# A change to a kernel

A Trainium2 kernel in Tile for eight cores. Each change is traced through the code before it is run; then its result is given, and at the end why.

## The inputs

From the reference program:

~~~python
D_MODEL = 1024
BATCH = 1
SEQ = 512
DEPTH = 2
GRID_W = 64
CTX_LEN = 256
MIX_W = D_MODEL
N_MIXERS = 4
GROUP_W = MIX_W // N_MIXERS
HEAD_DIM = 64
A_HEADS = GROUP_W // HEAD_DIM
A_KV_HEADS = A_HEADS // 2
A_WINDOW = 128
A_BLOCK = 128
B_CHUNK = 128
B_GROUPS = 4
B_GROUP_W = GROUP_W // B_GROUPS
C_POOLS = (2, 4, 8, 16)
C_GROUP_W = GROUP_W // len(C_POOLS)
D_HEADS = GROUP_W // HEAD_DIM
D_WIN_ROWS = 8
D_WIN_COLS = 16
FF_DIM = ((8 * D_MODEL + 3 * 256 - 1) // (3 * 256)) * 256
ROPE_BASE = 10000.0
NORM_EPS = 1e-6
NEG_INF = -1e30
IN_WIDTHS = (A_HEADS * HEAD_DIM, A_KV_HEADS * HEAD_DIM, A_KV_HEADS * HEAD_DIM,
             GROUP_W, GROUP_W,
             GROUP_W,
             D_HEADS * HEAD_DIM, D_HEADS * HEAD_DIM, D_HEADS * HEAD_DIM)
IN_TOTAL = sum(IN_WIDTHS)
kernel_name = "hymba_style_hybrid_dit_block"
_drawn_inputs = setup_float32
def setup_float32(seed: int = 0) -> dict:
    key = jax.random.key(0)
    ks = jax.random.split(key, 24)
    f32 = jnp.float32
    def nrm(k, shape, s):
        return jax.random.normal(k, shape, f32) * s
    D, L = D_MODEL, DEPTH
    return {
        "x": nrm(ks[0], (BATCH, SEQ, D), 1.0),
        "c": nrm(ks[1], (BATCH, D), 1.0),
        "ctx": nrm(ks[2], (BATCH, CTX_LEN, D), 1.0),
        "c_ctx": nrm(ks[3], (D,), 1.0),
        "w_mod": nrm(ks[4], (L, D, 6 * D), 0.5 * D ** -0.5),
        "b_mod": nrm(ks[5], (L, 6 * D), 0.02),
        "g_mix": 1.0 + nrm(ks[6], (L, D), 0.05),
        "g_ffn": 1.0 + nrm(ks[7], (L, D), 0.05),
        "w_in": nrm(ks[8], (L, D, IN_TOTAL), D ** -0.5),
        "w_out": nrm(ks[9], (L, MIX_W, D), MIX_W ** -0.5),
        "a_q_gain": 1.0 + nrm(ks[10], (L, HEAD_DIM), 0.05),
        "a_k_gain": 1.0 + nrm(ks[11], (L, HEAD_DIM), 0.05),
        "a_sink": nrm(ks[12], (L, A_HEADS), 0.5),
        "b_v_gain": 1.0 + nrm(ks[13], (L, GROUP_W), 0.05),
        "b_w_s": nrm(ks[14], (L, B_GROUPS, B_CHUNK, B_CHUNK), B_CHUNK ** -0.5),
        "b_b_s": 1.0 + nrm(ks[15], (L, B_GROUPS, B_CHUNK), 0.02),
        "c_w_pool": nrm(ks[16], (L, len(C_POOLS), C_GROUP_W, C_GROUP_W), C_GROUP_W ** -0.5),
        "c_scale": 1.0 + nrm(ks[17], (L, GROUP_W), 0.1),
        "d_q_gain": 1.0 + nrm(ks[18], (L, HEAD_DIM), 0.05),
        "d_k_gain": 1.0 + nrm(ks[19], (L, HEAD_DIM), 0.05),
        "d_rpb": nrm(ks[20], (L, D_HEADS, 2 * D_WIN_ROWS - 1, 2 * D_WIN_COLS - 1), 0.1),
        "w_gate": nrm(ks[21], (L, D, FF_DIM), D ** -0.5),
        "w_up": nrm(ks[22], (L, D, FF_DIM), D ** -0.5),
        "w_down": nrm(ks[23], (L, FF_DIM, D), FF_DIM ** -0.5),
    }
def setup_float32(seed=0):
    import zlib
    import numpy as np
    out = dict(_drawn_inputs(seed))
    spreads = {}
    factors = {'ctx': 2.943,
     'g_mix': 3.296,
     'g_ffn': 2.693,
     'a_q_gain': 8.0,
     'a_k_gain': 8.0,
     'a_sink': 8.0,
     'b_v_gain': 7.296,
     'b_b_s': 8.0,
     'c_scale': 3.061,
     'd_q_gain': 8.0,
     'd_k_gain': 8.0,
     'd_rpb': 39.765}
    for name, (base, spread) in spreads.items():
        noise = np.random.default_rng([zlib.crc32(name.encode()), seed]).standard_normal(out[name].shape)
        drawn = base * np.exp(spread * noise) if base else spread * noise
        out[name] = __import__('jax').numpy.asarray(drawn.astype(out[name].dtype))
    for name, factor in factors.items():
        out[name] = (out[name] * factor).astype(out[name].dtype)
    return out
def setup_inputs():
    return {k: jnp.asarray(v).astype(jnp.bfloat16) for k, v in setup_float32(0).items()}
~~~

## The kernel

This version passes the check below. Parts that the changes do not touch are left out, as marked.

~~~python
import numpy as np
import concourse.bass as bass
from concourse import mybir
BF = mybir.dt.bfloat16
F32 = mybir.dt.float32
AF = mybir.ActivationFunctionType
OP = mybir.AluOpType
AXL = mybir.AxisListType
AX = ("core_a", "core_b", "hbm")
GRP = [list(range(8))]
NEG = -1e30
def input_shard_spec():
# ... lines 13 to 25 left out
def _tables():
# ... lines 27 to 63 left out
    t["msk"] = _bf(np.concatenate([mul[:, fl], add[:, fl]], axis=2))
# ... lines 65 to 76 left out
    pc = np.zeros((8, 128, 8), np.float32)
    for r in range(8):
        if r < 4:
            pc[r, :, r] = 1.0
            pc[r, :, 5] = 1.0
        else:
            pc[r, :, 4] = NEG
            pc[r, :, 6] = 1.0
    t["pc"] = pc
    return t
def kernel(tc, ins, outs):
    nc = tc.nc
    T = {k: nc.inline_tensor(v, name="tab_" + k) for k, v in _tables().items()}
    from contextlib import ExitStack
    with ExitStack() as es:
        W = es.enter_context(tc.sbuf_pool(name="W", bufs=1))
        A = es.enter_context(tc.sbuf_pool(name="A", bufs=1))
# ... lines 94 to 96 left out
        PC = es.enter_context(tc.psum_pool(name="PC", bufs=2))
        dram = es.enter_context(tc.tile_pool(name="dram", bufs=1, space=bass.MemoryType.DRAM))
        def big():
            return PB.tile([128, 1024], F32, name="S")
        def sp(dt=F32):
            return PP.tile([128, 512 if dt == F32 else 1024], dt, name="pt")
        def sc(dt=F32):
            return PC.tile([128, 512 if dt == F32 else 1024], dt, name="bc")
        def exch(pairs, mode, stream=None, after=()):
            with ExitStack() as st:
                for t in after:
                    st.enter_context(tc.issue_after(t.ins))
# ... lines 109 to 115 left out
        gate = [None]
        def ld(out, in_, eng=None):
            d = (eng or nc.sync).dma_start(out=out, in_=in_)
            if gate[0] is not None:
                tc.add_manual_dep(d.ins, gate[0].ins.name, SYNC, reason="bulk load behind the exchange")
            return d
        pidS = nc.sync.partition_id()
        pidT = nc.tensor.partition_id()
        pidG = nc.gpsimd.partition_id()
        typ = pidS // 4
        c2 = W.tile([128, 2], BF, name="c2")
        nc.sync.dma_start(out=c2[:, 0:1], in_=ins["c"].rearrange("o d -> d o"))
        nc.scalar.dma_start(out=c2[:, 1:2], in_=ins["c_ctx"][:].rearrange("(d o) -> d o", o=1))
        wm0 = W.tile([128, 6144], BF, name="wm0", tag="wm")
        nc.sync.dma_start(out=wm0[:, 0:2048], in_=ins["w_mod"][0, :, 0:2048])
        cst = W.tile([128, 896], BF, name="cst")
        nc.scalar.dma_start(out=cst[:], in_=T["cst"][:, :])
# ... lines 133 to 135 left out
        nc.scalar.dma_start(out=xsh[0:64, :], in_=ins["x"][0])
        nc.scalar.dma_start(out=xsh[64:96, :], in_=ins["ctx"][0])
        vecr = W.tile([128, 128], BF, name="vecr")
        cs2 = W.tile([128, 2, 512], F32, name="cs2")
        cosT, sinT = cs2[:, 0, :], cs2[:, 1, :]
        pct = W.tile([128, 8], F32, name="pct")
        band = W.tile([128, 4, 96], BF, name="band")
        msk = W.tile([128, 2, 896], BF, name="msk")
        mulT, addT = msk[:, 0, :], msk[:, 1, :]
        vec2r = W.tile([16, 128], BF, name="vec2r")
        wqkv = [W.tile([128, 8, 192], BF, name=f"wqkv{l}") for l in range(2)]
        wbc = {}
# ... lines 148 to 156 left out
        rT = [W.tile([128, 896], BF, name=f"rT{l}") for l in range(2)]
        skr = W.tile([128, 2, 4], BF, name="skr")
        qoff = pidS * 64 + typ * 1024
        koff = typ * (pidS * 64 + 1280) + (1 - typ) * ((pidS // 2) * 64 + 256)
        voff = typ * (pidS * 64 + 1536) + (1 - typ) * ((pidS // 2) * 64 + 384)
        qoff, koff, voff = [nc.sync.snap(nc.s_assert_within(v, 0, 1984)) for v in (qoff, koff, voff)]
        def load_qkv(l):
            wi = ins["w_in"][l].rearrange("(k p) f -> p k f", p=128)
            ld(wqkv[l][:, :, 0:64], wi[:, :, bass.ds(qoff, 64)])
            ld(wqkv[l][:, :, 64:128], wi[:, :, bass.ds(koff, 64)])
# ... lines 167 to 173 stand in the diff
            nc.vector.memset(rp[:], 0.0)
            nc.gpsimd.dma_start(out=rp[:, :, 48:79], in_=ins["d_rpb"][:, bass.ds(pidG % 4, 1)].rearrange("l h a b -> (h a) l b"))
            nc.gpsimd.dma_start(out=scr[:].rearrange("(l a b) -> a l b", l=2, a=16)[0:15], in_=rp[:])
        def load_rT(l, eng):
            for r2 in range(2):
                o = l * 2048 + (1 - r2) * 128
                src = scr[o:o + 1]
                src = bass.AP(tensor=src.tensor, offset=src.offset, ap=[[1, 64], [128, 14], [1, 64]])
                ld(rT[l][r2 * 64:(r2 + 1) * 64, :].rearrange("p (m c) -> p m c", c=64), src, eng)
        def load_small(l):
            ws = ins["b_w_s"][l]
            ld(wsr[l][0:64], ws[:, bass.ds((pidS % 2) * 64, 64), :].rearrange("g p q -> p g q"))
            ld(wsr[l][64:96], ws[:, bass.ds((pidS % 4) * 32, 32), :].rearrange("g p q -> p g q"))
            ld(bsr[l][:, 0:64], ins["b_b_s"][l][:, bass.ds((pidS % 2) * 64, 64)])
            ld(bsr[l][:, 64:96], ins["b_b_s"][l][:, bass.ds((pidS % 4) * 32, 32)])
            nc.gpsimd.memset(wpool[l][:], 0.0)
            for g2 in range(2):
                ld(wpool[l][g2 * 64:(g2 + 1) * 64, :, g2 * 64:(g2 + 1) * 64],
                   ins["c_w_pool"][l].rearrange("(a b) c d -> b c a d", b=2)[g2])
        def load_out(l):
            wo[l] = W.tile([128, 8, 1024], BF, name=f"wo{l}", tag="wo")
            w = ins["w_out"][l]
            ld(wo[l][:, 4:8, :], w[256:768, :].rearrange("(k p) n -> p k n", p=128))
            for half, base in ((0, 0), (1, 768)):
                v = w[base:base + 256, :].rearrange("(R j p) n -> j R p n", R=4, j=4)
                for j in range(4):
                    ld(wo[l][half * 64:(half + 1) * 64, j, :], v[j])
        def load_gu(l):
            ld(wg[l][:], ins["w_gate"][l].rearrange("(k p) f -> p k f", p=128))
            ld(wu[l][:], ins["w_up"][l].rearrange("(k p) f -> p k f", p=128))
# ... lines 204 to 224 stand in the diff
        nc.vector.memset(one1[:], 1.0)
        epst = W.tile([128, 1], F32, name="epst")
        nc.vector.memset(epst[:], 1e-6)
        act = nc.scalar.activation
        V = nc.vector
        mm = nc.tensor.matmul
        def lnexp():
            return nc.scalar.preload_act_table_set("natural_log_exp_and_others")
        HS = [slice(0, 4), slice(4, 8)]
        last = [None]
# ... lines 235 to 238 left out
        def modulation(l, wm, s0, s1):
            return mod_send(l, mod_mm(wm, s0, s1), s0, s1)
        def mod_mm(wm, s0, s1):
            n = (s1 - s0) * 8
            ps = sc()
# ... lines 244 to 247 left out
        def mod_send(l, ps, s0, s1):
# ... lines 249 to 252 left out
            return mg, send([(mg[:], mp[:], "R p f -> S p R f")], "repeat", stream="m")
        def mod_finish(l, mg, s0, s1):
            n = (s1 - s0) * 8
            md = mod[l][:, s0:s1].rearrange("p s k v -> p (s k v)")
            V.tensor_reduce(md, mg[:].rearrange("p r f -> p f r"), AXL.X, OP.add)
            mv = mod[l][:, s0:s1].rearrange("p s k v -> p (s k) v")
            b = vec[:, l * 48 + s0 * 8:l * 48 + s1 * 8].unsqueeze(2).to_broadcast([128, n, 2])
            V.tensor_add(mv, mv, b)
            for s, gb in ((1, 96), (4, 112)):
                if s0 <= s < s1:
                    v = mod[l][:, s]
                    g = vec[:, gb + l * 8:gb + l * 8 + 8].unsqueeze(2).to_broadcast([128, 8, 2])
                    V.scalar_tensor_tensor(v, v, 1.0, g, OP.add, OP.mult)
        def bc(l, s, v, n, h):
            return mod[l][:, s, 4 * h:4 * h + 4, v].unsqueeze(2).to_broadcast([128, 4, n])
        class Norm:
# ... lines 269 to 281 left out
            def sums(self):
                ps = sc() if self.n == 64 else sp()
                for k in range(8):
                    mm(ps[:, 0:self.n], ones, self.sq[:, k, :], start=k == 0, stop=k == 7)
                act(self.r[:], ps[:, 0:self.n], AF.Ln, bias=epst[:])
                act(self.r[:], self.r[:], AF.Exp, scale=-0.5)
# ... lines 288 to 292 left out
            def fin(self):
                n, v = self.n, self.v
                H = [A.tile([128, 4, 16 + 8 * n], BF, name=f"H{self.tag}{h}") for h in range(2)]
                prs = []
                for h, ks in enumerate(HS):
                    in1 = bc(self.l, self.s_sc, v, n, h) if self.early else self.rb()
                    V.tensor_tensor(self.a[:, ks], self.a[:, ks], in1, OP.mult)
                    V.tensor_tensor(self.hT[:, ks], self.a[:, ks], bc(self.l, self.s_sh, v, n, h), OP.add)
                    if self.pads:
                        nc.gpsimd.memset(H[h][:, :, 0:8], 0.0)
                        nc.gpsimd.memset(H[h][:, :, 8 + 8 * n:16 + 8 * n], 0.0)
                    prs.append((H[h][:, :, 8:8 + 8 * n], self.hT[:, ks, :], "R p k t -> S p k (R t)"))
                tr = send(prs, "repeat", stream="c" if v else None)
                return self.hT, H, tr
        vec2 = W.tile([128, 16], F32, name="vec2")
        def prep_gain(l, d):
            gq = W.tile([128, 1], F32, name=f"gq{l}")
            g2 = W.tile([128, 1], F32, name=f"g2{l}")
            V.tensor_mul(gq[:], vec2[:, 10 + l:11 + l], pct[:, 5:6])
            V.tensor_mul(g2[:], vec2[:, 12 + l:13 + l], pct[:, 6:7])
# ... lines 313 to 317 left out
        def prep_bias(l, d):
            skf = W.tile([128, 1], F32, name=f"skf{l}")
            sk = W.tile([128, 1], BF, name=f"sk{l}")
            t4 = W.tile([128, 4], F32, name=f"t4{l}")
            V.tensor_tensor(t4[:], skr[:, l, :], pct[:, 0:4], OP.mult)
            V.tensor_reduce(skf[:], t4[:], AXL.X, OP.add)
            V.tensor_add(sk[:], skf[:], pct[:, 4:5])
            TT = W.tile([128, 896], BF, name=f"TT{l}")
            V.tensor_tensor(TT[:], rT[l][:], mulT, OP.mult)
            V.tensor_tensor(TT[:], TT[:], addT, OP.add)
            d.update(TT=TT, sk=sk)
        def prep_bc(l, d):
            wsT = W.tile([128, 4, 96], BF, name=f"wsT{l}")
            tp = sc(BF)
            for g in range(4):
                nc.tensor.transpose(tp[:, g * 96:(g + 1) * 96], wsr[l][:, g, :], ident[0:96, 0:96])
            V.tensor_copy(wsT[:].rearrange("p g t -> p (g t)"), tp[:, 0:384])
            bsb = W.tile([128, 2, 96], F32, name=f"bsb{l}")
            ps = sc()
            for gp in range(2):
                mm(ps[:, gp * 96:(gp + 1) * 96], sel[:, gp, :], bsr[l][:], start=True, stop=True)
            V.tensor_copy(bsb[:].rearrange("p g t -> p (g t)"), ps[:, 0:192])
            d.update(wsT=wsT, bsb=bsb)
        class QK:
            def __init__(self, l, H, n, pr, tag):
                self.l, self.H, self.n, self.pr = l, H, n, pr
                self.ss = {}
                Tn = 8 * n
                self.ps = [big(), big()] if n == 64 else [sp()]
                self.sq = A.tile([128, Tn], BF, name=f"qsq{n}")
                self.sd = A.tile([128, Tn], F32, name=f"qsd{n}")
                self.q = A.tile([64, Tn], BF, name=f"qT{tag}")
                self.k = A.tile([64, Tn], BF, name=f"kT{tag}")
                if n == 64:
                    self.qn = A.tile([128, Tn], BF, name="qn")
                    self.t1 = A.tile([128, Tn], F32, name="t1")
            def p(self, i):
                return self.ps[i][:, 0:256]
            def proj(self, i):
                for k in range(8):
                    mm(self.p(i), wqkv[self.l][:, k, 0:128], self.H[k // 4][:, k % 4, 8 + 256 * i:264 + 256 * i], start=k == 0, stop=k == 7)
            def square(self, i):
                c = slice(256 * i, 256 * i + 256)
                act(self.sq[:, c], self.p(i), AF.Square)
                if self.n == 64:
                    nc.scalar.copy(self.qn[:, c], self.p(i))
                    V.scalar_tensor_tensor(self.t1[:, c], self.p(i), self.pr["gq"][:], cosT[:, c], OP.mult, OP.mult)
            def sums(self, i):
                c = slice(256 * i, 256 * i + 256)
                ss = self.ss[i] = sp() if self.n == 64 else self.ps[i]
                mm(ss[:, 256:512], oblk, self.sq[:, c], start=True, stop=True)
                if self.n == 64:
                    mm(ss[:, 0:256], self.pr["rg"][:], self.qn[:, c], start=True, stop=True)
                act(self.sd[:, c], ss[:, 256:512], AF.Ln, bias=epst[:])
                act(self.sd[:, c], self.sd[:, c], AF.Exp, scale=-0.5)
            def rope(self, i):
                c = slice(256 * i, 256 * i + 256)
                t2 = A2.tile([128, 256], F32, name="t2")
                V.tensor_tensor(t2[:], self.ss[i][:, 0:256], sinT[:, c], OP.mult)
                V.tensor_tensor(self.t1[:, c], self.t1[:, c], t2[:], OP.add)
            def fin(self, i):
                c = slice(256 * i, 256 * i + 256)
                if self.n == 64:
                    V.tensor_tensor(self.k[:, c], self.t1[64:128, c], self.sd[64:128, c], OP.mult)
                    V.tensor_tensor(self.q[:, c], self.t1[0:64, c], self.sd[0:64, c], OP.mult)
                else:
# ... lines 384 to 398 stand in the diff
                self.pr, self.q, self.kts, self.vts, self.TT, self.asrc, self.n = pr, q, kts, vts, TT, asrc, n
                self.nk = sum(w for _, w in kts)
                self.rbo = 896 if n == 64 else 384
                self.S_, self.st, self.P, self.pt, self.PT, self.D, self.rb = {}, {}, {}, {}, {}, {}, {}
            def S(self, i, js=None):
                if i not in self.S_:
                    self.S_[i] = big() if self.n == 64 else sc()
                S = self.S_[i]
                o = 0
                for j, (kT, w) in enumerate(self.kts):
                    if js is None or j in js:
                        hasb = self.TT is not None and j == 0
                        if hasb:
                            b0 = 384 - 128 * i
                            mm(S[:, o:o + w], flip, self.TT[:, b0:b0 + w], start=True, stop=False)
                        mm(S[:, o:o + w], self.q[:, i * 128:(i + 1) * 128], kT[:, 0:w], start=not hasb, stop=True)
                    o += w
                if js is None or len(self.kts) - 1 in js:
                    mm(S[:, o:o + 1], ident, self.pr["sk"][:], start=True, stop=True)
            def sm(self, i):
                S, nk = self.S_[i], self.nk
                st = self.st[i] = A2.tile([128, 4], F32, name="st")
                V.tensor_reduce(st[:, 0:1], S[:, 0:nk + 1], AXL.X, OP.max, negate=True)
                P = self.P[i] = A2.tile([128, nk + 1], BF, name=f"P{self.n}")
                act(P[:], S[:, 0:nk + 1], AF.Exp, bias=st[:, 0:1], accum_out=st[:, 1:2])
            def T(self, i):
                nk = self.nk
                nkt = nk // 128
                st, S = self.st[i], self.S_[i]
# ... lines 428 to 430 left out
                pt = sp(BF)
# ... lines 432 to 436 left out
                mm(S[0:64, self.rbo:self.rbo + 128], one1[:], D[:], start=True, stop=True)
# ... lines 438 to 440 left out
                nc.scalar.copy(rb[:], S[0:64, self.rbo:self.rbo + 128])
                nc.scalar.copy(PT[:, hk:nkt], pv[:, hk:nkt])
            def pv(self, i):
                nd = 128 // self.n
                ps = sp()
                for kt, (v, vi) in enumerate(self.vts):
                    mm(ps[0:64, 0:128], v[:, vi, :], self.PT[i][:, kt, :], start=kt == 0, stop=kt == len(self.vts) - 1)
                V.tensor_tensor(self.asrc[:, i * nd:(i + 1) * nd, :], ps[0:64, 0:128].rearrange("p (s t) -> p s t", s=nd),
                                self.rb[i][:].rearrange("p (s t) -> p s t", s=nd), OP.mult)
            def send(self, tag):
                att = A.tile([128, 4, self.n], BF, name=f"att{tag}", tag=f"att{self.n}")
                tr = send([(att[:], self.asrc[:], "R (j p) S t -> S (R p) j t")], "rearrange", stream="c" if self.n == 32 else None)
                return att, tr
        class Mix:
            def __init__(self, l, pr, streams):
                self.l, self.pr, self.streams = l, pr, streams
# ... lines 457 to 460 left out
                self.vps = sc()
                self.ups = sc()
                self.cps, self.cins = {}, {}
            def uv(self, j):
                l = self.l
                hT, H, n = self.streams[j]
                o = self.offs[j]
                dv = 2 if n == 64 else 4
                for k in range(8):
                    mm(self.vps[:, j * 256:j * 256 + 256], H[k // 4][:, k % 4, bass.ds((pidT // dv) * 128 + 8, 128)],
                       wbc[l][:, k, 256:512], start=k == 0, stop=k == 7)
                for m in range(2):
                    for k in range(8):
                        mm(self.ups[:, m * 96 + o:m * 96 + o + n], wbc[l][:, k, m * 128:(m + 1) * 128], hT[:, k, :], start=k == 0, stop=k == 7)
            def gelu(self):
                ns, Wd = len(self.streams), self.Wd
                act(self.gv[:, 0:ns], self.vps[:].rearrange("p (a b) -> p a b", a=2)[:, 0:ns], AF.Gelu_apprx_tanh)
                act(self.u[:, :, 0:Wd], self.ups[:, 0:192].rearrange("p (m t) -> p m t", m=2)[:, :, 0:Wd], AF.Gelu_apprx_tanh)
                lnexp()
            def c(self, j):
                hT, H, n = self.streams[j]
                w = n + 16
                cps = sc()
                for k in range(8):
                    mm(cps[0:w, 0:256], H[k // 4][:, k % 4, bass.ds(pidT * n, w)], wbc[self.l][:, k, 512:768], start=k == 0, stop=k == 7)
                self.cps[j] = cps
# ... lines 487 to 493 stand in the diff
                for j in range(len(self.streams)):
                    bs = A.tile([128, 6], F32, name=f"bst{j}")
                    V.bn_stats(bs[:], self.gv[:, j])
                    mv = A.tile([128, 4], F32, name=f"bmv{j}")
                    V.bn_aggr(mv[:, 0:2], bs[:])
                    act(mv[:, 2:3], mv[:, 1:2], AF.Ln, bias=epst[:])
                    act(mv[:, 3:4], mv[:, 2:3], AF.Exp, scale=-0.5)
                    mvs.append(mv)
                self.mvs = mvs
            def vhat(self):
                for j, mv in enumerate(self.mvs):
                    vh = A.tile([128, 256], BF, name=f"vh{j}")
                    V.tensor_scalar(vh[:], self.gv[:, j], mv[:, 0:1], mv[:, 3:4], OP.subtract, OP.mult)
                    self.vh.append(vh)
            def pool(self):
                l, Wd = self.l, self.Wd
                pps = sc()
                for j, ((hT, H, n), o) in enumerate(zip(self.streams, self.offs)):
                    cin = self.cins[j]
                    for g in range(4):
                        mm(pps[(g % 2) * 64:(g % 2) * 64 + 64, (g // 2) * 96 + o:(g // 2) * 96 + o + n],
                           cin[:, g * 64:(g + 1) * 64], band[0:n + 16, g, o:o + n], start=True, stop=True)
# ... lines 516 to 518 left out
            def z(self):
                l, Wd = self.l, self.Wd
                zps = sc()
                zv = zps[:, 0:192].rearrange("p (m t) -> p m t", m=2)
                for (hT, H, n), o, vh in zip(self.streams, self.offs, self.vh):
                    for g in range(4):
                        mm(zv[(g % 2) * 64:(g % 2) * 64 + 64, g // 2, o:o + n], vh[:, g * 64:(g + 1) * 64],
                           self.pr["wsT"][:, g, o:o + n], start=True, stop=True)
                ops_ = sc()
# ... lines 528 to 533 left out
                for gp in range(2):
                    V.scalar_tensor_tensor(zt[:, gp, 0:Wd], zv[:, gp, 0:Wd], vec2[:, 6 + 2 * l + gp:7 + 2 * l + gp],
                                           self.pr["bsb"][:, gp, 0:Wd], OP.mult, OP.add)
                V.tensor_tensor(mb[:, 0:2, 0:Wd], zt[:, :, 0:Wd], self.u[:, :, 0:Wd], OP.mult)
        class Out:
            def __init__(self, l, mb, o, xt, n, tag):
# ... lines 540 to 542 left out
                self.ps = [(big() if n == 64 else sc())[:, 0:4 * n].rearrange("p (d t) -> p d t", d=4) for _ in range(2)]
# ... lines 544 to 555 left out
                ks = HS[h]
                V.tensor_tensor(self.x1[:, ks], self.ps[h], bc(self.l, 2, self.v, self.n, h), OP.mult)
                V.tensor_tensor(self.x1[:, ks], self.x1[:, ks], self.xt[:, ks], OP.add)
        class FFN:
            def __init__(self, l, H, n, xt, chunks=None):
                self.l, self.H, self.n, self.xt = l, H, n, xt
                self.v = 0 if n == 64 else 1
                self.Tn = 8 * n
                self.av = A.tile([128, 3, self.Tn], BF, name=f"act{n}")
                self.x2 = A.tile([128, 8, n], F32, name="x2x" if n == 64 else "x2c")
                self.chunks = chunks or [[0, 1, 2, 3], [4, 5, 6, 7]]
# ... lines 567 to 578 stand in the diff
                    mm(self.ps[f][0:M, o:o + self.Tn], wt[:, k, f * 128:f * 128 + M], self.H[k // 4][:, k % 4, 8:8 + self.Tn], start=k == 0, stop=k == 7)
            def silu(self, f):
                M = 128 if f < 2 else 96
                ps, Tn = self.ps[f], self.Tn
                if self.n == 64:
                    s = A2.tile([128, Tn], BF, name="sg")
                    act(s[0:M], ps[0:M, 0:Tn], AF.Silu)
                    V.tensor_tensor(self.av[0:M, f, :], ps[0:M, Tn:2 * Tn], s[0:M], OP.mult)
                    return
                t = self.t[f] = A2.tile([128, Tn], F32, name="sgc")
                V.tensor_scalar(t[0:M], ps[0:M, 0:Tn], -1.0, 43.0, OP.mult, OP.min)
                act(t[0:M], t[0:M], AF.Exp)
                act(t[0:M], t[0:M], AF.Ln, bias=1.0)
                act(t[0:M], t[0:M], AF.Exp, scale=-1.0)
            def gate(self, f):
                M = 128 if f < 2 else 96
                ps, Tn, t = self.ps[f], self.Tn, self.t[f]
                V.tensor_tensor(t[0:M], ps[0:M, 0:Tn], t[0:M], OP.mult)
                V.tensor_tensor(self.av[0:M, f, :], ps[0:M, Tn:2 * Tn], t[0:M], OP.mult)
            def down(self, c, d):
                ch = self.chunks[c]
                if d == 0:
                    self.src = A.tile([128, 8, len(ch), self.n], BF, name=f"ds{self.n}{c}", tag=f"ds{self.n}{c}" if c < 2 else "ds320")
                dt = ch[d]
                ps = sp() if self.n == 64 or d % 2 else sc()
# ... lines 604 to 610 stand in the diff
                return send([(dst[:], self.src[:], "R p S d t -> S p R d t")], "rearrange",
                            stream="c" if self.n == 32 else (None, "b", "d")[c])
            def reduce(self, c):
                ch = self.chunks[c]
                n, x2, dc = self.n, self.x2, len(ch)
                ps = big()
                for r in range(8):
                    mm(ps[:, 0:dc * n], ident, self.dst[c][:, r].rearrange("p d t -> p (d t)"), start=r == 0, stop=r == 7)
                for o in range(0, dc, 4):
                    ks = slice(ch[o], ch[o] + min(4, dc))
                    m = ks.stop - ks.start
# ... lines 622 to 628 stand in the diff
        act(cs[:], c2[:], AF.Silu)
        lnexp()
        mg, trm = modulation(0, wm0, 0, 2)
        load_rT(0, nc.gpsimd)
        xT = A.tile([128, 8, 64], F32, name="xT0")
        xTc = A.tile([128, 8, 32], F32, name="xT0c")
        tp = sc(BF)
        for k in range(8):
            nc.tensor.transpose(tp[:, k * 96:(k + 1) * 96], xsh[:, k * 128:(k + 1) * 128], ident[0:96, 0:96])
        tv = tp[:, 0:768].rearrange("p (k t) -> p k t", k=8)
        V.tensor_copy(xT[:], tv[:, :, 0:64])
# ... lines 640 to 645 left out
            ncx.half(h)
        nx.sums()
        ncx.sums()
        tp = sc(BF)
        nc.tensor.transpose(tp[:, 0:128], vecr[:], ident)
        vec = W.tile([128, 128], F32, name="vec")
        V.tensor_copy(vec[:], tp[:, 0:128])
        nx.pre()
        ncx.pre()
        mod_finish(0, mg, 0, 2)
# ... lines 656 to 665 stand in the diff
        ld(band[:].rearrange("p a b -> p (a b)"), T["band"][bass.ds(pidS, 1)].rearrange("o p g f -> (o p) (g f)"))
        load_out(0)
        load_gu(0)
        load_rT(1, nc.sync)
        tp = sc(BF)
        nc.tensor.transpose(tp[:, 0:16], vec2r[:], ident[0:16, 0:16])
        V.tensor_copy(vec2[:], tp[:, 0:16])
        prs = [dict(), dict()]
# ... lines 674 to 694 stand in the diff
            at.T(0)
            at.T(1)
            f[1]()
            at.S(2)
            at.sm(2)
            at.pv(0)
            at.S(3)
            at.sm(3)
            at.pv(1)
            f[2]()
            at.T(2)
            at.T(3)
            f[3]()
# ... lines 708 to 743 stand in the diff
            ld(wm1[:, h * 2048:(h + 1) * 2048], ins["w_mod"][1, :, h * 2048:(h + 1) * 2048])
        gate[0] = tra
        load_dn(0)
        mx.pool()
        mx.z()
        atc.S(0)
        atc.S(1)
        ox = Out(0, mx.mb, 0, xT, 64, "x0")
        ox.mbpart()
        mod_finish(0, later[0], 2, 6)
        atc.sm(0)
        atc.sm(1)
        atc.T(0)
        atc.T(1)
# ... lines 758 to 765 left out
        nx.sums()
        mps = mod_mm(wm1, 0, 6)
        _, H2x, trx = nx.fin()
        mg1, _ = mod_send(1, mps, 0, 6)
        oc = Out(0, mx.mb, 64, xTc, 32, "c0")
        oc.mbpart()
        ncx = Norm(0, oc.x1, 32, 3, 4, "c")
        for h in range(2):
            oc.attpart(attc, h)
            ncx.half(h)
        ncx.sums()
        _, H2c, trc = ncx.fin()
        gate[0] = trc
        load_qkv(1)
        load_uv(1)
# ... lines 781 to 806 stand in the diff
        fx.reduce(0)
        nx.half(0)
        for d in range(4, 8):
            fc.down(0, d)
        fc.a2a(0)
# ... lines 812 to 817 stand in the diff
        load_out(1)
        load_gu(1)
        fc.reduce(0)
        ncx = Norm(1, fc.x2, 32, 0, 1, "c")
        ncx.half(0)
        ncx.half(1)
# ... lines 824 to 849 stand in the diff
        mx.pool()
        mx.z()
        ox = Out(1, mx.mb, 0, fx.x2, 64, "x1")
        ox.mbpart()
        nx = Norm(1, ox.x1, 64, 3, 4, "x")
        for h in range(2):
            ox.attpart(att, h)
            nx.half(h)
# ... lines 858 to 864 stand in the diff
            w = len(ch)
            xb = A2.tile([128, w, 64], BF, name="xb")
            V.tensor_copy(xb[:], fx.x2[:, ch[0]:ch[0] + w])
            tp = sc(BF)
            for k in range(w):
                nc.tensor.transpose(tp[0:64, k * 128:(k + 1) * 128], xb[:, k, :], ident)
            osrc = A2.tile([64, 128 * w], BF, name="osrc")
            V.tensor_copy(osrc[:], tp[0:64, 0:128 * w])
            og = W.tile([64, 8, 128 * w], BF, name=f"og{c}", tag=("wm", "wbc", "wo")[c])
            send([(og[:], osrc[:], "R p f -> S p R f")], "repeat", stream=("o", "p", "q")[c])
            nc.sync.dma_start(out=outs[0][0].rearrange("(r t) d -> t r d", r=8)[:, :, ch[0] * 128:(ch[0] + w) * 128], in_=og[:])
~~~

## The check

Each version is built for the chip and then run in the instruction-level simulator with its race detector on. The run must end, and the outputs must be finite and agree with the reference within bounds. A version can fail by a data race, a semaphore race, a deadlock, NaN or inf, wrong values, a read of memory that it has not written, or a refusal by the build. The simulator fills memory that was never written with NaN and refuses most reads of bytes that still belong to an earlier tile. Tile gives a tile its slot at its first write; tiles of one tag take their slots in the order in which the code first writes them, while other ready work may be reordered; a deadlock over slots is found when the kernel is built.

## Change 1, to the kernel above

~~~diff
--- before.py
+++ after.py
@@ -167,7 +167,8 @@
             ld(wqkv[l][:, :, 128:192], wi[:, :, bass.ds(voff, 64)])
         def load_uv(l):
             wbc[l] = W.tile([128, 8, 768], BF, name=f"wbc{l}", tag="wbc")
-            ld(wbc[l][:, :, 0:512], ins["w_in"][l].rearrange("(k p) f -> p k f", p=128)[:, :, 512:1024])
+            for h in (1, 0):
+                ld(wbc[l][:, :, 256 * h:256 * h + 256], ins["w_in"][l].rearrange("(k p) f -> p k f", p=128)[:, :, 512 + 256 * h:768 + 256 * h])
         def load_c(l):
             ld(wbc[l][:, :, 512:768], ins["w_in"][l].rearrange("(k p) f -> p k f", p=128)[:, :, 1024:1280])
         def load_rpb():
@@ -204,21 +205,11 @@
         def load_dn(l):
             ld(wd[l][:, 0:2, :], ins["w_down"][l][0:256].rearrange("(k p) f -> p k f", p=128))
             ld(wd[l][0:96, 2, :], ins["w_down"][l][256:352])
+        nc.vector.memset(vec2r[:], 0.0)
         load_rpb()
         ld(cs2[:].rearrange("p a b -> p (a b)"), T["cs"][bass.ds(typ, 1)].rearrange("o p f -> (o p) f"))
         ld(vecr[0:96, :], ins["b_mod"].rearrange("l (k p) -> (l k) p", p=128))
         ld(vecr[96:112, :], ins["g_mix"].rearrange("l (k p) -> (l k) p", p=128))
-        ld(vecr[112:128, :], ins["g_ffn"].rearrange("l (k p) -> (l k) p", p=128))
-        nc.vector.memset(vec2r[:], 0.0)
-        ld(vec2r[10:12, 0:64], ins["a_q_gain"][:, :])
-        ld(vec2r[10:12, 64:128], ins["a_k_gain"][:, :])
-        ld(vec2r[12:14, 0:64], ins["d_q_gain"][:, :])
-        ld(vec2r[12:14, 64:128], ins["d_k_gain"][:, :])
-        ld(vec2r[2:6, :], ins["c_scale"].rearrange("l (k p) -> (l k) p", p=128))
-        ld(vec2r[6:10, :], ins["b_v_gain"].rearrange("l (k p) -> (l k) p", p=128))
-        ld(pct[:], T["pc"][bass.ds(pidS, 1)].rearrange("o p f -> (o p) f"))
-        sk_ap = ins["a_sink"][:, :]
-        ld(skr[:], bass.AP(tensor=sk_ap.tensor, offset=sk_ap.offset, ap=[[0, 128], [4, 2], [1, 4]]))
         ENG = mybir.EngineType
         es.enter_context(tc.manual_schedule(engines={ENG.PE, ENG.Activation, ENG.DVE, ENG.SP}))
         one1 = W.tile([128, 64], BF, name="one1")
@@ -384,15 +375,15 @@
                     gq = self.pr["gq"]
                     V.scalar_tensor_tensor(self.k[:, c], self.p(i)[64:128], gq[64:128], self.sd[64:128, c], OP.mult, OP.mult)
                     V.scalar_tensor_tensor(self.q[:, c], self.p(i)[0:64], gq[0:64], self.sd[0:64, c], OP.mult, OP.mult)
-        def v_proj(l, H, n, tag, pool=None):
+        def v_proj(l, H, n, tag, on_act=False):
             nt = 8 * n // 128
-            ps = (pool or sp)()
+            ps = sp()
             for t in range(nt):
                 for k in range(8):
                     mm(ps[:, t * 64:(t + 1) * 64], H[k // 4][:, k % 4, 8 + 128 * t:136 + 128 * t],
                        wqkv[l][:, k, 128:192], start=k == 0, stop=k == 7)
             v = A.tile([128, nt, 64], BF, name=f"v{tag}")
-            V.tensor_copy(v[:].rearrange("p a b -> p (a b)"), ps[:, 0:nt * 64])
+            (nc.scalar.copy if on_act else V.tensor_copy)(v[:].rearrange("p a b -> p (a b)"), ps[:, 0:nt * 64])
             return v
         class Att:
             def __init__(self, pr, q, kts, vts, TT, asrc, n):
@@ -487,7 +478,7 @@
             def cin(self, j):
                 w = self.streams[j][2] + 16
                 cin = self.cins[j] = A.tile([w, 256], BF, name=f"cin{w - 16}")
-                V.tensor_copy(cin[:], self.cps[j][0:w, 0:256])
+                nc.scalar.copy(cin[:], self.cps[j][0:w, 0:256])
             def ln(self):
                 self.vh = []
                 mvs = []
@@ -567,12 +558,10 @@
                 self.dst = []
                 self.ps = {}
                 self.t = {}
-            def up(self, f, w, nwarm=0):
+            def up(self, f, w):
                 M = 128 if f < 2 else 96
                 if w == 0:
                     self.ps[f] = big() if self.n == 64 else (big() if f else sc())
-                    if nwarm:
-                        warm(self.ps[f], nwarm)
                 o = w * self.Tn
                 wt = (wg, wu)[w][self.l]
                 for k in range(8):
@@ -604,7 +593,7 @@
                 for f in range(3):
                     M = 128 if f < 2 else 96
                     mm(ps[:, 0:self.Tn], wd[self.l][0:M, f, dt * 128:(dt + 1) * 128], self.av[0:M, f, :], start=f == 0, stop=f == 2)
-                (V.tensor_copy if d % 2 else nc.scalar.copy)(self.src[:, :, d, :], ps[:, 0:self.Tn].rearrange("p (s t) -> p s t", s=8))
+                (nc.scalar.copy if d % 2 else V.tensor_copy)(self.src[:, :, d, :], ps[:, 0:self.Tn].rearrange("p (s t) -> p s t", s=8))
             def a2a(self, c):
                 dst = A.tile([128, 8, len(self.chunks[c]), self.n], BF, name=f"dd{self.n}{c}", tag=f"dd{self.n}{c}" if c < 2 else "dd320")
                 self.dst.append(dst)
@@ -622,7 +611,8 @@
                     g = mod[self.l][:, 5, ks, self.v].unsqueeze(2).to_broadcast([128, m, n])
                     V.tensor_tensor(x2[:, ks], ps[:, o * n:(o + m) * n].rearrange("p (d t) -> p d t", d=m), g, OP.mult)
                     V.tensor_tensor(x2[:, ks], x2[:, ks], self.xt[:, ks], OP.add)
-        def warm(ps, n):
+        def warm(n):
+            ps = sc()
             for _ in range(n):
                 mm(ps[:, 0:512], ident, cst[:, 0:512], start=True, stop=True)
         cs = W.tile([128, 2], BF, name="cs")
@@ -656,10 +646,21 @@
         hTx, Hx, trx = nx.fin()
         hTc, Hc, trc = ncx.fin()
         gate[0] = trm
+        ld(msk[:].rearrange("p a b -> p (a b)"), T["msk"][bass.ds(typ, 1)].rearrange("o p f -> (o p) f"))
         load_qkv(0)
+        ld(vecr[112:128, :], ins["g_ffn"].rearrange("l (k p) -> (l k) p", p=128))
+        ld(vec2r[10:12, 0:64], ins["a_q_gain"][:, :])
+        ld(vec2r[10:12, 64:128], ins["a_k_gain"][:, :])
+        ld(vec2r[12:14, 0:64], ins["d_q_gain"][:, :])
+        ld(vec2r[12:14, 64:128], ins["d_k_gain"][:, :])
+        ld(vec2r[2:6, :], ins["c_scale"].rearrange("l (k p) -> (l k) p", p=128))
+        ld(vec2r[6:10, :], ins["b_v_gain"].rearrange("l (k p) -> (l k) p", p=128))
+        ld(pct[:], T["pc"][bass.ds(pidS, 1)].rearrange("o p f -> (o p) f"))
+        sk_ap = ins["a_sink"][:, :]
+        ld(skr[:], bass.AP(tensor=sk_ap.tensor, offset=sk_ap.offset, ap=[[0, 128], [4, 2], [1, 4]]))
+        gate[0] = trx
+        load_uv(0)
         gate[0] = trc
-        load_uv(0)
-        ld(msk[:].rearrange("p a b -> p (a b)"), T["msk"][bass.ds(typ, 1)].rearrange("o p f -> (o p) f"))
         load_c(0)
         ld(wm0[:, 2048:6144], ins["w_mod"][0, :, 2048:6144])
         load_small(0)
@@ -674,21 +675,29 @@
         prep_gain(0, prs[0])
         prep_gain(1, prs[1])
         nop = lambda: None
-        def qkv_x(l, Hx, pr, nwarm):
+        def qkv_x(l, Hx, pr):
             qx = QK(l, Hx, 64, pr, "x")
-            warm(qx.ps[0], nwarm)
             for i in range(2):
                 qx.proj(i)
                 qx.square(i)
             for i in range(2):
                 qx.sums(i)
-            if l == 0:
-                prep_bias(0, pr)
             for i in range(2):
                 qx.rope(i)
                 qx.fin(i)
-            return qx
+            vx = v_proj(l, Hx, 64, "x")
+            return qx, vx
+        def kv_c(l, Hc, pr):
+            qc = QK(l, Hc, 32, pr, "c")
+            qc.proj(0)
+            qc.square(0)
+            qc.sums(0)
+            qc.fin(0)
+            vc = v_proj(l, Hc, 32, "c", True)
+            return qc, vc
         def attention(at, f):
+            at.S(0)
+            at.S(1)
             at.sm(0)
             at.sm(1)
             f[0]()
@@ -708,36 +717,29 @@
             at.pv(2)
             at.pv(3)
         pr = prs[0]
-        qx = qkv_x(0, Hx, pr, 10)
+        prep_bias(0, pr)
+        warm(10)
+        qx, vx = qkv_x(0, Hx, pr)
+        qc, vc = kv_c(0, Hc, pr)
         mx = Mix(0, pr, [(hTx, Hx, 64), (hTc, Hc, 32)])
         mx.uv(0)
-        qc = QK(0, Hc, 32, pr, "c")
-        qc.proj(0)
-        qc.square(0)
-        qc.sums(0)
-        qc.fin(0)
-        mx.uv(1)
-        mx.gelu()
         asrc = A.tile([64, 8, 64], BF, name="asrc")
         asrcc = A.tile([64, 8, 32], BF, name="asrcc")
-        at = Att(pr, qx.q, [(qx.k, 512), (qc.k, 256)], None, pr["TT"], asrc, 64)
-        for i in range(2):
-            at.S(i)
-        vx = v_proj(0, Hx, 64, "x")
-        vc = v_proj(0, Hc, 32, "c")
         vcl = [(vc, i) for i in range(2)]
-        at.vts = [(vx, i) for i in range(4)] + vcl
+        at = Att(pr, qx.q, [(qx.k, 512), (qc.k, 256)], [(vx, i) for i in range(4)] + vcl, pr["TT"], asrc, 64)
         atc = Att(pr, qc.q, [(qc.k, 256)], vcl, None, asrcc, 32)
         later = []
-        def f1():
-            later.append(modulation(0, wm0, 2, 6)[0])
         def f2():
+            mx.c(0)
             mx.c(1)
             mx.cin(0)
             mx.cin(1)
+            later.append(modulation(0, wm0, 2, 6)[0])
+            mx.ln()
+        def f3():
             prep_bc(0, pr)
-            mx.ln()
-        attention(at, [lambda: mx.c(0), f1, f2, mx.vhat])
+            mx.vhat()
+        attention(at, [lambda: mx.uv(1), mx.gelu, f2, f3])
         att, tra = at.send("x0")
         wm1 = W.tile([128, 6144], BF, name="wm1", tag="wm")
         for h in range(3):
@@ -781,26 +783,38 @@
         load_small(1)
         fx = FFN(0, H2x, 64, ox.x1)
         fc = FFN(0, H2c, 32, oc.x1, [list(range(8))])
-        def up_x(fx, nwarm):
+        def up_x(fx, mid=nop):
             for f in range(3):
                 for w in range(2):
-                    fx.up(f, w, nwarm if f + w == 0 else 0)
+                    fx.up(f, w)
                 fx.silu(f)
+                if f == 0:
+                    mid()
             lnexp()
         def down(F):
             for c, ch in enumerate(F.chunks):
                 for d in range(len(ch)):
                     F.down(c, d)
                 F.a2a(c)
-        up_x(fx, 3)
-        mod_finish(1, mg1, 0, 6)
         prep_bias(1, prs[1])
+        warm(3)
+        up_x(fx, lambda: mod_finish(1, mg1, 0, 6))
         for f in range(3):
             for w in range(2):
                 fc.up(f, w)
-            fc.silu(f)
-            fc.gate(f)
-        down(fx)
+            if f < 2:
+                fc.silu(f)
+                fc.gate(f)
+        fx.down(0, 0)
+        fc.silu(2)
+        fx.down(0, 1)
+        fc.gate(2)
+        fx.down(0, 2)
+        fx.down(0, 3)
+        fx.a2a(0)
+        for d in range(4):
+            fx.down(1, d)
+        fx.a2a(1)
         for d in range(4):
             fc.down(0, d)
         nx = Norm(1, fx.x2, 64, 0, 1, "x", True)
@@ -812,6 +826,7 @@
         fx.reduce(1)
         nx.half(1)
         nx.sums()
+        warm(2)
         hTx, Hx, trx = nx.fin()
         gate[0] = trx
         load_c(1)
@@ -824,26 +839,19 @@
         ncx.sums()
         hTc, Hc, trc = ncx.fin()
         pr = prs[1]
-        qx = qkv_x(1, Hx, pr, 4)
+        warm(2)
+        qx, vx = qkv_x(1, Hx, pr)
+        qc, vc = kv_c(1, Hc, pr)
         mx = Mix(1, pr, [(hTx, Hx, 64)])
         mx.uv(0)
-        qc = QK(1, Hc, 32, pr, "c")
-        qc.proj(0)
-        qc.square(0)
-        qc.sums(0)
-        qc.fin(0)
-        mx.gelu()
-        at = Att(pr, qx.q, [(qx.k, 512), (qc.k, 256)], None, pr["TT"], asrc, 64)
-        for i in range(2):
-            at.S(i)
-        vx = v_proj(1, Hx, 64, "x")
-        vc = v_proj(1, Hc, 32, "c")
-        at.vts = [(vx, i) for i in range(4)] + [(vc, i) for i in range(2)]
+        prep_bc(1, pr)
+        at = Att(pr, qx.q, [(qx.k, 512), (qc.k, 256)], [(vx, i) for i in range(4)] + [(vc, i) for i in range(2)], pr["TT"], asrc, 64)
         def f2():
+            mx.c(0)
             mx.cin(0)
-            prep_bc(1, pr)
             mx.ln()
-        attention(at, [lambda: mx.c(0), nop, f2, mx.vhat])
+            warm(2)
+        attention(at, [lambda: warm(2), mx.gelu, f2, mx.vhat])
         att, tra = at.send("x1")
         gate[0] = tra
         load_dn(1)
@@ -858,7 +866,8 @@
         nx.sums()
         _, H2x, trx = nx.fin()
         fx = FFN(1, H2x, 64, ox.x1, [[0, 1, 2, 3], [4, 5], [6, 7]])
-        up_x(fx, 9)
+        warm(9)
+        up_x(fx)
         down(fx)
         for c, ch in enumerate(fx.chunks):
             fx.reduce(c)
~~~

### Trace

1. Hunks in diff order.
- `load_uv`: one DMA into `wbc[l][:, :, 0:512]` becomes two of 256 columns, h=1 then h=0.
- Setup: the `vec2r` memset moves up. The loads of `vecr[112:128]`, `vec2r` rows, `pct` and `skr` leave this place.
- `v_proj`: always `sp()`; the copy is optionally on ScalarE.
- `cin`: copy moves to ScalarE. `up`: loses its warm matmuls. `down`: copy engines are swapped.
- `warm(n)`: now takes its own `sc()` tile (pool PC, tag "bc", bufs=2).
- After `nx.fin()`/`ncx.fin()`: the `msk` load moves up, the removed loads return, and `load_uv(0)` is gated on `trx`.
- `qkv_x` includes `v_proj`; `kv_c` is new; `attention` issues S(0) and S(1) itself.
- Layer 0 mixing order: `mx.uv(1)` and `mx.gelu` go inside `attention`.
- FFN: `up_x(mid)`, with the fc/fx steps interleaved.
- Layer 1: `warm(2)`, `uv(0)`, then `prep_bc(1, pr)`, with `mx.gelu` as f[1] of `attention`.
- Final FFN: `warm(9)` before `up_x`.

2. `load_uv`. h=1 fills columns 256:512 from source 768:1024; h=0 fills 0:256 from 512:768. Together these equal the old 0:512 from 512:1024. `load_c` fills 512:768 as before. Coverage is complete.

3. Who writes `vecr[112:128]` before its first read? The printed order is `ncx.sums()`, `nc.tensor.transpose(tp[:, 0:128], vecr[:], ident)`, `V.tensor_copy(vec[:], tp[:, 0:128])`, `mod_finish(0, mg, 0, 2)`, `nx.fin()`, `ncx.fin()`, and only then `ld(vecr[112:128, :], ins["g_ffn"]...)`. The transpose reads all 128 partitions, and setup now fills only 0:96 and 96:112. The later load is a write after the read, so dependency tracking orders it behind the transpose. The 16 rows are unwritten in every printed line before the transpose. Columns 112:128 of `vec` feed `mod_finish` for s=4 (`(4, 112)`), so g_ffn is lost. In simulation this is a read of NaN-filled bytes: a real fault, met when the simulator runs.

4. The other moved loads. The `vec2r` memset stands before its loads, and `tp[:, 0:16]` is transposed from `vec2r[:]` after `load_rT(1, nc.sync)`, later than the moved loads. `pct` is first read in `prep_gain`, and `skr` and `msk` in `prep_bias(0, pr)`, all later. These close on that order.

5. ScalarE copies. `v_proj(..., True)` and `cin` read PSUM fp32 and write bf16 SBUF; `down` does the same on either engine. The Trainium skill's PSUM page allows ScalarE and VectorE to read PSUM, so these operands are legal.

6. `sc()` slots in layer 0. `tile([128, 512...], name="bc")` has one tag with two slots, for F32 and BF alike. `warm(10)` takes a slot and its matmuls are its only users, so it frees when they end. `kv_c` uses `sp()` through QK with n=32 and through `v_proj`. `Mix` then makes `vps` and `ups`, both first written in `mx.uv(0)`: both slots are held until `gelu` reads them. Does anything ask for an `sc()` before `gelu`? S(0) and S(1) use `big()` since n=64; `sm` takes no PSUM; f[0] is `mx.uv(1)`, which writes the same two tiles; `at.T` uses `sp(BF)`; f[1] is `mx.gelu`. Only f2's `c(0)` asks next, after `gelu`. The layer 0 order is sound on the printed lines.

7. `sc()` slots in layer 1. `warm(2)` comes and goes. `Mix(1, ...)` makes `vps` and `ups`; `mx.uv(0)` writes them, `vps` in the k loop of 8 matmuls, then `ups` for m=0,1. Both slots are now held. The next code line is `prep_bc(1, pr)`: `tp = sc(BF)`, first written by the transpose for g=0. This third "bc" tile needs a slot, and a slot comes back only after `gelu` has read `vps` or `ups`. That call is now `attention(at, [lambda: warm(2), mx.gelu, f2, mx.vhat])`, element f[1].

8. Can `gelu` run ahead of the transposes? `manual_schedule` names PE, Activation, DVE and SP, so their instructions keep code order. On ScalarE, `gelu` stands behind the `act(P[:], ..., AF.Exp...)` of `sm(0)`. That Exp needs S(0), matmuls issued on TensorE from within `attention`, behind the `prep_bc` transposes. The chain is: transpose waits for a slot; slot waits for `gelu`; `gelu` waits behind the Exp of `sm(0)`; that Exp waits for S(0); S(0) is behind the transpose on PE. The cycle closes, whatever the timing.

9. Could one of the two tiles be free early? `gelu` reads both: `self.vps[:]` in the first act and `self.ups[:, 0:192]` in the second. Nothing printed reads them earlier or releases them. In the passing version `mx.gelu()` stood before the attention, and `prep_bc(1, pr)` in f2 after it, so the slots were free. f[0]'s `warm(2)` is a second request of the same kind: also an `sc()` ahead of `gelu`.

10. Remaining places. In `up_x`, `warm(3)` takes an `sc()` that frees at its last matmul. `fc.up` takes `sc()` for f=0, read by its silu and gate before f=1. `fc.gate(2)` precedes any `fc.down`, so all `av` slices are written first. `fx.down(0, 0..3)` is followed by `a2a(0)`, then chunk 1: complete. The deeper A2 depths are in left-out lines and decide nothing here.

11. Weighing. Two faults follow: the unwritten `vecr` rows (step 3), which show when the simulator runs, and the slot cycle of layer 1 (steps 7 to 9), certain on the fixed engine orders. A slot deadlock is found while the kernel is being built, before any simulated read. The forecast is therefore a deadlock first, with the unwritten read as the fault that would follow if the build went through.

Verdict before the run: it deadlocks (chance of passing: 2 in 100).

### Result

The version deadlocked.

~~~text
concourse.bass_interp.DeadlockException: Deadlock detected!
Tile og1_2240 (needed by I-2242, InstRemoteDMABroadcastHostgenTriggerAnt from kernel.py::109) is waiting for a slot of tag 'wbc' of pool 'W' (bufs=1); all of that tag's slots are held by wbc1_1226.
Tile bc_1761 (needed by I-1762, InstMatmult from kernel.py::324) is waiting for a slot of tag 'bc' (without tag= or offset=, a tile's tag is its name) of pool 'PC' (bufs=2); all of that tag's slots are held by bc_1734, bc_1735.
If the tiles on a line above must be live at the same time, raise bufs= for their tag or give some of them another tag.
Core 0, ins I-1763, InstMatmult from kernel.py::324 deadlocked waiting for instruction I-1762, InstMatmult from kernel.py::324 to start in instruction I-1763
Core 0, ins I-1764, InstMatmult from kernel.py::324 deadlocked waiting for instruction I-1763, InstMatmult from kernel.py::324 to start in instruction I-1764
Core 0, ins I-1766, InstTensorCopy from kernel.py::325 deadlocked waiting for instruction I-1763, InstMatmult from kernel.py::324 to complete in instruction I-1766
Core 0, ins I-1766, InstTensorCopy from kernel.py::325 deadlocked waiting for instruction I-1765, InstMatmult from kernel.py::324 to complete in instruction I-1766
Core 0, ins I-1766, InstTensorCopy from kernel.py::325 deadlocked waiting for instruction I-1764, InstMatmult 
~~~

## Trying a fix

Steps 7 to 9 found it: `bc_1761` is `tp` of `prep_bc(1, pr)`, and `bc_1734`, `bc_1735` are `vps`, `ups`. Step 9's f[0] `warm(2)` repeats the slip. `og1_2240` merely waits for `wbc1_1226`, read by blocked matmuls. Step 3's unwritten `vecr` rows are mended too.

~~~diff
--- before.py
+++ after.py
@@ -211,4 +211,5 @@
         ld(vecr[0:96, :], ins["b_mod"].rearrange("l (k p) -> (l k) p", p=128))
         ld(vecr[96:112, :], ins["g_mix"].rearrange("l (k p) -> (l k) p", p=128))
+        ld(vecr[112:128, :], ins["g_ffn"].rearrange("l (k p) -> (l k) p", p=128))
         ENG = mybir.EngineType
         es.enter_context(tc.manual_schedule(engines={ENG.PE, ENG.Activation, ENG.DVE, ENG.SP}))
@@ -649,5 +650,4 @@
         ld(msk[:].rearrange("p a b -> p (a b)"), T["msk"][bass.ds(typ, 1)].rearrange("o p f -> (o p) f"))
         load_qkv(0)
-        ld(vecr[112:128, :], ins["g_ffn"].rearrange("l (k p) -> (l k) p", p=128))
         ld(vec2r[10:12, 0:64], ins["a_q_gain"][:, :])
         ld(vec2r[10:12, 64:128], ins["a_k_gain"][:, :])
@@ -843,7 +843,7 @@
         qx, vx = qkv_x(1, Hx, pr)
         qc, vc = kv_c(1, Hc, pr)
+        prep_bc(1, pr)
         mx = Mix(1, pr, [(hTx, Hx, 64)])
         mx.uv(0)
-        prep_bc(1, pr)
         at = Att(pr, qx.q, [(qx.k, 512), (qc.k, 256)], [(vx, i) for i in range(4)] + [(vc, i) for i in range(2)], pr["TT"], asrc, 64)
         def f2():
@@ -852,5 +852,5 @@
             mx.ln()
             warm(2)
-        attention(at, [lambda: warm(2), mx.gelu, f2, mx.vhat])
+        attention(at, [mx.gelu, lambda: warm(2), f2, mx.vhat])
         att, tra = at.send("x1")
         gate[0] = tra
~~~

`prep_bc(1, pr)` takes its two `bc` tiles before `mx.uv(0)` writes `vps` and `ups`, and frees them by VectorE copies. `mx.gelu` then frees both slots before the next `warm(2)`. The `g_ffn` load again precedes the transpose. No tile or byte is added. The remaining risk is a fault that the deadlock hid, in the reordered FFN or in left-out lines. Chance of passing: 86 in 100.

The patched version passed the check.

The run confirms that the deadlock is gone and that the patched version holds no other fault that the check finds; the patched version was not run on a chip. The patch cures the fault. It gives up four placements of the change: `prep_bc(1, pr)` no longer follows `mx.uv(0)`, the `g_ffn` load is back in setup, filler matmuls no longer stand between `sm(1)` and `at.T(0)`, and `gelu` runs ahead of the copies of `at.T(0)`. No run tested the f[0] swap or the `vecr` hunk alone, so neither is proven.

## Why change 1 failed

The rule that decides the case comes from the check's text: a tile gets its slot at its first write, and with `bufs=2` a third `bc` tile waits until one of the two is released. `manual_schedule` names both TensorE and ScalarE, so neither side of the cycle can be reordered. Before the change, `mx.gelu()` stood ahead of `attention` and `prep_bc(1, pr)` in f2, so both slots were released before the next request.

The f[0] `warm(2)` would close a cycle of its own through `at.T(0)`: its copies stand ahead of `gelu` on ScalarE, and its matmuls stand behind the filler ones on TensorE.

On a chip. The build stops while the instructions are being ordered, so no program exists and nothing reaches a chip.

The trace in hindsight. The forecast was right, by the true cause, and steps 7 to 9 decided it. Step 9 also named the f[0] `warm(2)`, which the patched version puts behind `gelu`; that this alone would deadlock is not run. Two details of step 10 are false. "In `up_x`, `warm(3)` takes an `sc()`": the call stands before `up_x`, after `prep_bias(1, prs[1])`. "The deeper A2 depths": no hunk of the change touches a pool's depth. Nothing rests on either. The second fault of step 3, rows 112 to 127 of `vecr` loaded after the transpose, is mended in the patched version by the load in setup; its effect is not run. The pass bears out step 6: layer 0 keeps its order in the patched version.

To carry over. When the last reader of some tiles (here `gelu`) is moved later under a manual schedule, or the first write of another tile of their tag is moved ahead of it, list the tiles of that tag first written between the tiles' writer and that reader. Count those live at the same time against the tag's `bufs`. Where one must wait for a slot, check that the reader which frees it does not itself stand behind the waiting instruction.
